# A change to a kernel

A Trainium2 kernel in raw Bass. Each change is traced through the code before it is run; then its result is given, and at the end why.

## The inputs

From the reference program:

~~~python
D_MODEL = 1024
BATCH = 1
SEQ = 512
DEPTH = 1
CHUNK = 64
SG_BLOCK = 128
A_WIDTH = 1024
A_GROUPS = 8
A_GROUP_DIM = A_WIDTH // A_GROUPS
B_WIDTH = 1024
B_GROUPS = 8
CONV_WIDTH = 3
D_FF = 4 * D_MODEL
N_BRANCHES = 2
EPS = 1e-6
IN_COLS = 2 * A_WIDTH + 3 * B_WIDTH + N_BRANCHES * D_MODEL
Q_BLOCK = 128
SB_HEAD_DIM = 64
SB_HEADS = (D_MODEL // 2) // SB_HEAD_DIM
SB_WIDTH = SB_HEADS * SB_HEAD_DIM
GLA_HEADS = 4
GLA_DV = (D_MODEL // 2) // GLA_HEADS
GLA_DK = GLA_DV // 2
GLA_VWIDTH = GLA_HEADS * GLA_DV
GLA_KWIDTH = GLA_HEADS * GLA_DK
GLA_GATE_RANK = 16
GLA_TAU = 16.0
MIX_WIDTH = SB_WIDTH + GLA_VWIDTH
D_FF_2 = 2816
N_MOD = 6
IN_SPLITS = (SB_WIDTH, SB_WIDTH, SB_WIDTH,
             GLA_KWIDTH, GLA_KWIDTH, GLA_VWIDTH,
             GLA_VWIDTH, GLA_GATE_RANK)
IN_WIDTH = sum(IN_SPLITS)
_drawn_inputs = setup_inputs
def setup_inputs(seed=0):
    out = dict(first_inputs(seed))
    for name, value in second_inputs(seed + 1).items():
        if name != "x":
            out[name + "_2"] = value
    return out
def setup_inputs(seed=0):
    import zlib
    import numpy as np
    out = dict(_drawn_inputs(seed))
    spreads = {}
    factors = {'b_gate': 8.0,
     'g_norm1_2': 2.686,
     'g_gla_out_2': 6.492,
     'g_norm2_2': 3.897,
     'b_conv_2': 8.0,
     'g_final_2': 2.878}
    for name, (base, spread) in spreads.items():
        noise = np.random.default_rng([zlib.crc32(name.encode()), seed]).standard_normal(out[name].shape)
        drawn = base * np.exp(spread * noise) if base else spread * noise
        out[name] = __import__('jax').numpy.asarray(drawn.astype(out[name].dtype))
    for name, factor in factors.items():
        out[name] = (out[name] * factor).astype(out[name].dtype)
    return out
~~~

## The kernel

This version passes the check below. Parts that the changes do not touch are left out, as marked.

~~~python
from contextlib import ExitStack
import concourse.bass as bass
from concourse import mybir
P = 128
S = 512
D = 1024
KT = D // P
UNIT = 256
NBLK = S // P
EPS = 1e-6
F2 = 2816
SB_HEADS, SB_DIM = 8, 64
GLA_HEADS, DK, DV, CHUNK = 4, 64, 128, 64
NCH = S // CHUNK
RANK = 16
# ... lines 16 to 28 left out
OPERANDS = [("x0", 8), ("n1", 8), ("u", 8), ("bg", 8), ("pb", 8), ("n2", 8), ("ff", 32), ("n3", 8), ("gla", 4),
            ("n4", 8), ("mlp", 16), ("last", 6)]
MADE = {}
for _name, _n in OPERANDS:
    MADE[_name] = sum(n for _, n in OPERANDS[:len(MADE)])
VALUES = [(name, n) for name, n in OPERANDS if name not in ("x0", "bg", "n2")] + [("final", 8)]
# ... lines 35 to 41 left out
ADA = 3 * P
# ... lines 43 to 45 left out
N_ITEMS = len(ITEMS) * SB_HEADS // HEADS_AT_ONCE
TILE_KINDS = [("v", 4), ("q", 2), ("k", 2), ("gk", 2), ("gv", 4), ("q", 2), ("k", 2), ("gq", 2), ("gg", 4)]
MIX_TILES = []
for _name, _n in TILE_KINDS:
    _seen = sum(kind == _name for kind, _ in MIX_TILES)
    MIX_TILES += [(_name, _seen + m) for m in range(_n)]
MIX_TILE = {kind: t for t, kind in enumerate(MIX_TILES)}
Z_BOUND = 40.0
# ... lines 54 to 70 stand in the diff
        for part in range(PARTS):
            order.append(("part", (t, part * KT // PARTS, (part + 1) * KT // PARTS)))
            order += others.get((t, part), [])
            if shaped:
                order.append(("sp", shaped.pop()))
            step = attend.get((t, part))
            if step is not None:
                if step < N_ITEMS:
                    order.append(("z", step))
                    shaped.append(step)
                if step == 0:
                    order.append(("decayed", 1))
                if 1 <= step <= N_ITEMS:
# ... lines 84 to 90 stand in the diff
    def ends_tile(event):
        return event[0] == "tile" or (event[0] == "part" and event[1][2] == KT)
    order, held, late = [], None, []
    for event in MIXER:
        if event[0] in ("tile", "part"):
            if held is not None:
                order += [held] + late
            held, late = None, []
            if ends_tile(event):
                held = event
        elif held is None or event[0] in ("turn_v", "turn_k", "turn_gv", "turn_o", "z") or event in (("fg", 1), ("fg", 2)):
            order.append(event)
        else:
            late.append(event)
    return order + ([held] if held is not None else []) + late
VECTOR_MIXER = vector_order()
AUX2 = {e: n for n, e in enumerate(e for e in MIXER if e[0] in ("turn_v", "fg", "turn_k", "turn_gv", "kv", "o", "turn_o"))}
def item(m):
    pair, kind = m // len(ITEMS), m % len(ITEMS)
    blocks = [(i, P * i, S - P * i, c0) for i, c0 in ITEMS[kind]]
    return pair, kind, blocks, sum(width for _, _, width, _ in blocks)
def build(nc, a, out):
    ctx = ExitStack()
    with ctx:
# ... lines 115 to 127 left out
        raw = [sb(f"raw{j}", KT * UNIT) for j in range(2)]
# ... lines 129 to 131 left out
        gates = sb("gates", KT * S)
# ... lines 133 to 141 left out
        rms = sb("rms_by_token", 2 * NBLK)
        tA = [sb(f"value{j}", S) for j in range(2)]
        tB = sb("evacuated", 2 * S)
        yb = sb("conv_or_gate", 4 * S)
        shared = sb("ada_or_attention", 6 * S)
        acc = sb("ada_sums", ADA)
# ... lines 148 to 151 left out
        ident = sb("identity", P)
# ... lines 153 to 157 left out
        before = sb("key_before_query", P)
# ... lines 159 to 165 left out
        Z = [two_aux, two_banks]
# ... lines 167 to 188 left out
        X_BANKS = [aux[3], ps[3], ps[2], aux[2]]
# ... lines 190 to 194 left out
        gain_loaded, vec_loaded, late_loaded, ws_loaded, small_loaded = (
            sem(n) for n in ("gain_loaded", "vec_loaded", "late_loaded", "ws_loaded", "small_loaded"))
        x_loaded = [sem(f"x_loaded{c}") for c in range(4)]
        consts, masks_begun = sem("consts"), sem("masks_begun")
        rows_turned, table_kept, ws_turned, ws_kept, x_turned, x_kept = (
            sem(n) for n in ("rows_turned", "table_kept", "ws_turned", "ws_kept", "x_turned", "x_kept"))
# ... lines 201 to 206 left out
        sq_done, sum_added, sq3_done, sum3_added, norm_summed, rms_done, inv_done, norm_spread = (
            sem(n) for n in ("sq_done", "sum_added", "sq3_done", "sum3_added", "norm_summed", "rms_done", "inv_done",
# ... lines 209 to 211 left out
        mixed, mix_biased, tap0, tap1, tap2 = (sem(n) for n in ("mixed", "mix_biased", "tap0", "tap1", "tap2"))
        ada_landed, ada_step, ada_turned, mod_done = (sem(n) for n in ("ada_landed", "ada_step", "ada_turned", "mod_done"))
# ... lines 214 to 217 left out
        g_abs, g_exp, g_log, g_sp, g_cum, g_rest, g_dec, k_dec, g_state, o_sq, g_inv, g_scaled = (
            sem(n) for n in ("g_abs", "g_exp", "g_log", "g_sp", "g_cum", "g_rest", "g_dec", "k_dec", "g_state",
                             "o_sq", "g_inv", "g_scaled"))
        o_sum, o_log = sem("o_sum"), sem("o_log")
        reset_ready, gate_done = sem("reset_ready"), sem("gate_done")
# ... lines 223 to 231 left out
        LAST_K = (F2 - 2 * D) // P
        mixer_columns = [2 * S, 2 * S + UNIT, 0, S, 3 * S + UNIT, 4 * S, 4 * S + UNIT, UNIT, S + UNIT, 3 * S,
                         5 * S, 5 * S + UNIT]
        def gate_columns(part):
            return hi0[:, 0:KT * 2 * RANK].rearrange("p (k e n) -> p k e n", e=2, n=RANK)[:, :, part, :]
# ... lines 237 to 242 left out
        def mix_slot(kind):
            t = MIX_TILE[kind]
            return bank_read[t % 4], MIX_Q + t // 4 + 1
        NORM = {name: n for n, name in enumerate(["n1", "n2", "n3", "between", "n4", "final"])}
# ... lines 247 to 253 left out
        def _(sp):
            xt = a["x"][0].rearrange("(b p) n -> p b n", p=P)
            def load_x(c):
                cs = slice(c * 2 * P, (c + 1) * 2 * P)
                sp.dma_start(gates[:, :].rearrange("p (b n) -> p b n", b=NBLK)[:, :, cs], xt[:, :, cs])\
                  .then_inc(x_loaded[c], 16)
            def unit(q, j, w, row_tile, column, k_tiles=KT):
                if not (isinstance(q, int) and q == 0):
                    sp.wait_ge(w_lo_done, 4 * (q - 1) + 2 * j + 2)
                sp.dma_start(raw[j][:, 0:k_tiles * UNIT].rearrange("p (k n) -> p k n", n=UNIT),
                             rows(w)[:, bass.ds(row_tile, k_tiles), bass.ds(column, UNIT)])\
                  .then_inc(raw_landed[j], 16)
            def columns(q0, w, c0, n=2):
                with sp.Fori(0, n) as i:
# ... lines 268 to 277 stand in the diff
            columns(F["ga"], w_in, 5 * D)
            columns(F["pa"], a["w_proj_a"][0], 0)
            columns(F["cg"], w_in, 3 * D)
            columns(F["xs"], w_in, 4 * D)
            columns(F["bg"], w_in, 2 * D)
            columns(F["gb"], w_in, 6 * D)
            columns(F["pb"], a["w_proj_b"][0], 0)
            columns(F["out"], a["w_out"][0], 0)
            with sp.Fori(0, 4) as c:
                for part in range(2):
                    with sp.Fori(0, 2) as i:
                        q = F["ff"] + 4 * c + 2 * part + i
                        for j in range(2):
                            if part == 0:
                                unit(q, j, a["w_ff1"][0], 0, D * c + 2 * UNIT * i + UNIT * j)
                            else:
                                unit(q, j, a["w_ff2"][0], KT * c, 2 * UNIT * i + UNIT * j)
            for u, c0 in enumerate(mixer_columns):
                unit(MIX_Q + u // 2, u % 2, a["w_in_2"][0], 0, c0)
            columns(F["out2"], a["w_out_2"][0], 0)
            w_up, w_down = a["w_up_2"][0], a["w_down_2"][0]
            with sp.Fori(0, 2) as c:
                with sp.Fori(0, 4) as i:
                    for j in range(2):
                        unit(F["mlp"] + 6 * c + i, j, w_up, 0, D * c + UNIT * i + F2 * j)
                with sp.Fori(0, 2) as i:
                    for j in range(2):
                        unit(F["mlp"] + 6 * c + 4 + i, j, w_down, KT * c, 2 * UNIT * i + UNIT * j)
            for i in range(3):
                for j in range(2):
                    unit(F["last_up"] + i, j, w_up, 0, 2 * D + UNIT * i + F2 * j)
            for i in range(2):
                for j in range(2):
                    unit(F["last_down"] + i, j, w_down, 2 * KT, 2 * UNIT * i + UNIT * j, LAST_K)
            ov = out[0].rearrange("(b p) n -> p b n", p=P)
            gv = gates[:, :].rearrange("p (b n) -> p b n", b=NBLK)
# ... lines 314 to 318 left out
        def _(pool):
            pool.memset(ident[:, :], 0.0).then_inc(masks_begun, 1)
# ... lines 321 to 323 left out
            pool.affine_select(out=ident[:, :], in_=ident[:, :], compare_op=ALU.not_equal, fill=1.0, base=0,
# ... lines 325 to 330 left out
            pool.memset(mean_w, 1.0 / D).then_inc(consts, 1)
# ... lines 332 to 334 left out
            pool.wait_ge(x_loaded[3], 16)
# ... lines 336 to 338 left out
            for part in range(2):
                pool.dma_start(wfg[RANK * part:RANK * (part + 1), :], a["w_fg2_2"][0]).then_inc(small_loaded, 16)
            pool.dma_start(raw_gf[:, :].rearrange("p (k n) -> p k n", n=RANK),
                           rows(a["w_in_2"][0])[:, :, 6 * S:6 * S + RANK]).then_inc(small_loaded, 16)
            with pool.Fori(0, 16) as piece:
                pool.wait_ge(ada_step, 1 + KT * piece)
# ... lines 345 to 353 left out
        def _(pe):
            def stream(q, tiles, op, ready=None, k_tiles=KT, first=0, last=None, free=None, bank=None):
                last = k_tiles if last is None else last
                if first == 0:
                    for k in tiles:
                        pe.wait_ge(w_lo_done, 4 * q + k + 1)
                        if free is not None:
                            pe.wait_ge(*free)
                        elif not (isinstance(q, int) and q == 0):
                            pe.wait_ge(bank_read[k], q)
                a_hi, a_lo = OP[op]
                for kt in range(first, last):
                    if ready is not None:
                        ready(kt)
                    ah, al = a_hi[:, kt * S:(kt + 1) * S], a_lo[:, kt * S:(kt + 1) * S]
                    for k in tiles:
                        wh, wl = w_hi[k][:, kt * P:(kt + 1) * P], w_lo[k][:, kt * P:(kt + 1) * P]
                        dst = ps[k] if bank is None else bank
                        pe.matmul(dst[:, :], wh, ah, start=(kt == 0), stop=False)
                        pe.matmul(dst[:, :], wh, al, start=False, stop=False)
                        mm = pe.matmul(dst[:, :], wl, ah, start=False, stop=(kt == k_tiles - 1))
                        if kt == k_tiles - 1:
                            mm.then_inc(tile_done, 1)
            def stream_quad(q, op, ready, k_tiles=KT):
                stream(q, (0, 1), op, ready, k_tiles)
                for k in (2, 3):
                    stream(q, (k,), op, None, k_tiles)
            def made(base):
                return lambda kt: pe.wait_ge(operand, base + kt + 1)
            def quads(name, op, base, n=2):
                with pe.Fori(0, n) as i:
# ... lines 385 to 390 stand in the diff
                mm.then_inc(ada_turned, 1)
            def quads_and_ada(name, op, base, piece):
                with pe.Fori(0, 2) as i:
                    stream(F[name] + i, (0, 1), op, made(base))
                    ada_turn(piece + i)
                    for k in (2, 3):
                        stream(F[name] + i, (k,), op)
            def turn(dst, src, signal):
                for b in range(NBLK):
                    mm = pe.transpose(dst[:, b * P:(b + 1) * P], src[:, b * P:(b + 1) * P], ident[:, :])
                mm.then_inc(signal, 1)
            def sum_squares(norm):
                if norm == "between":
                    pe.wait_ge(sum_added, summed(norm, 9))
                    for b in range(NBLK):
                        mm = pe.matmul(aux[0][:, b:b + 1], ssum[:, b * P:(b + 1) * P], mean_w, start=True, stop=True)
                    mm.then_inc(norm_summed, 1)
                    return
                if norm == "n3":
                    pe.wait_ge(sum3_added, 8)
                    sums, last = ssum3, sq3[1]
                else:
                    pe.wait_ge(sum_added, summed(norm, 8))
                    sums, last = ssum[:, :], tb(1)
# ... lines 415 to 421 left out
                for b in range(NBLK):
                    mm = pe.matmul(aux[0][:, b:b + 1], last[:, b * P:(b + 1) * P], mean_w, start=False,
                                   stop=(b == NBLK - 1), skip_group_check=True)
                mm.then_inc(norm_summed, 1)
            def spread_rms(norm, bank=1):
                pe.wait_ge(inv_done, NORM[norm] + 1)
                for b in range(NBLK):
                    mm = pe.matmul(aux[bank][:, b * P:(b + 1) * P],
                                   rms[:, NBLK + b:NBLK + b + 1].to_broadcast([P, P]), ident[:, :], start=True, stop=True)
                mm.then_inc(norm_spread, 1)
# ... lines 432 to 446 stand in the diff
                    mm = pe.transpose(aux[2 + g // 4][:, g % 4 * P:(g % 4 + 1) * P], ws_rows[:, g * P:(g + 1) * P],
                                      ident[:, :])
                mm.then_inc(ws_turned, 1)
            def v_turn(n):
                pe.wait_ge(v_gelu, n + 1)
                if n >= 2:
                    pe.wait_ge(v_kept, n - 1)
                turn(aux[n % 2], tb(n % 2), v_turned)
            def mix(g):
                if g == 0:
                    pe.wait_ge(ws_kept, 3)
                    pe.wait_ge(v_normed, NBLK)
                if g == 2:
                    pe.wait_ge(ws_kept, 3)
                    pe.wait_ge(table_kept, 3)
                if g >= 4:
                    pe.wait_ge(mix_biased, g - 3)
                for b in range(NBLK):
# ... lines 465 to 481 stand in the diff
                    v_turn(6)
                    v_turn(7)
                if n == 1:
                    pe.wait_ge(late_loaded, 9 * 16)
                    for g, r in ((1, 78), (2, P), (3, 3 * F2T - P + F2T)):
                        mm = pe.transpose(aux[2][:, g * P:g * P + r], vec_rows[0:r, g * P:(g + 1) * P], ident[0:r, 0:r])
                    mm.then_inc(rows_turned, 1)
# ... lines 489 to 492 left out
            quads_and_ada("ga", 0, MADE["n1"], 0)
            quads_and_ada("pa", 1, MADE["u"], 2)
            quads_and_ada("cg", 0, MADE["n1"], 4)
            quads("xs", 0, MADE["n1"])
            quads_and_ada("bg", 0, MADE["n1"], 6)
            quads_and_ada("gb", 0, MADE["n1"], 8)
            quads("pb", 1, MADE["bg"])
            quads("out", 0, MADE["pb"])
            def ff_quad(c, part, i, piece=None):
                base = MADE["n2"] if part == 0 else MADE["ff"] + KT * c
                q = F["ff"] + 4 * c + 2 * part + i
                stream(q, (0, 1), 1 - part, made(base))
                if piece is not None:
                    ada_turn(piece)
                for k in (2, 3):
                    stream(q, (k,), 1 - part)
            def first_ff_quad():
                q = F["ff"]
                stream(q, (0, 1), 1, made(MADE["n2"]), first=0, last=3)
                sum_squares("n2")
                stream(q, (0, 1), 1, made(MADE["n2"]), first=3, last=6)
                spread_rms("n2")
                stream(q, (0, 1), 1, made(MADE["n2"]), first=6)
                for k in (2, 3):
                    stream(q, (k,), 1)
# ... lines 518 to 531 left out
            spread_rms("n3")
# ... lines 533 to 536 left out
            def turn_into_aux2(src):
                for b in range(NBLK):
                    mm = pe.transpose(aux[2][:, b * P:(b + 1) * P], src[:, b * P:(b + 1) * P], ident[:, :])
                return mm
            def low_rank():
                pe.wait_ge(gf_lo, 1)
                for kt in range(KT):
# ... lines 544 to 546 left out
                    mm = pe.matmul(aux[2][0:RANK, :], hi0[:, c0:c0 + RANK], lo1[:, kt * S:(kt + 1) * S],
                                   start=False, stop=(kt == KT - 1), skip_group_check=True)
                return mm
            def chunk_products(r):
                pair, par = r // 2, r % 2
                half = slice(par * CHUNK, (par + 1) * CHUNK)
                for b in range(NBLK):
                    for e in range(2):
                        h = 2 * pair + e
                        mm = pe.matmul(aux[2][e * DK:(e + 1) * DK, b * P:(b + 1) * P],
# ... lines 557 to 559 left out
            def read_states(r):
                pair, first = r // 2, r % 2 * NCH // 2
                for m in range(NCH // 2):
                    c = first + m
                    st = (pair * NCH + c) * DV
                    for e in range(2):
                        part = slice(e * DK, (e + 1) * DK)
                        mm = pe.matmul(aux[2][part, m * DV:(m + 1) * DV], gq[pair][part, c * CHUNK:(c + 1) * CHUNK],
# ... lines 568 to 571 left out
            for event in MIXER:
# ... lines 573 to 584 left out
                elif kind == "turn_v":
                    pe.wait_ge(*mix_slot(("v", n)))
                    fill(event, lambda: turn_into_aux2(tb(n % 2)))
                elif kind == "turn_gv":
                    pe.wait_ge(*mix_slot(("gv", n)))
# ... lines 590 to 596 left out
                elif kind == "turn_k":
                    pe.wait_ge(k_dec, n + 1)
# ... lines 599 to 601 left out
                elif kind == "o":
                    pe.wait_ge(g_state, (NCH - 1) * (n // 2 + 1))
                    pe.wait_ge(*mix_slot(("gq", n // 2)))
# ... lines 605 to 607 left out
                elif kind == "z":
                    pair, which, blocks, width = item(n)
                    if which == 0:
                        pe.wait_ge(*mix_slot(("k", pair)))
# ... lines 612 to 614 left out
                    for i, t0, cols, c0 in blocks:
                        for e in range(HEADS_AT_ONCE):
                            part = slice(e * SB_DIM, (e + 1) * SB_DIM)
                            mm = pe.matmul(Z[n % 2][:, e * S + c0:e * S + c0 + cols], k_t[part, t0:t0 + P], q_t[part, t0:S],
                                           start=(c0 == 0), stop=True, skip_group_check=True)
                    mm.then_inc(z_done, 1)
                elif kind == "tri":
# ... lines 622 to 629 left out
                    for e in range(HEADS_AT_ONCE):
# ... lines 631 to 635 left out
                        mm = pe.matmul(zb[:, e * S + P:e * S + P + cols], neg_one[:, :], old,
                                       start=False, stop=True, skip_group_check=True)
                    mm.then_inc(tri_done, 1)
                elif kind == "pv":
                    pair, which, blocks, width = item(n)
                    pe.wait_ge(w_masked, n + 1)
                    if n == 0:
                        pe.wait_ge(aux2_read, AUX2[("turn_v", 3)] + 1)
                        pe.wait_ge(x_kept, 2 * KT)
                    if which == 0 and pair > 0:
                        pe.wait_ge(attn_lo, pair)
                    for i, t0, cols, c0 in blocks:
                        for e in range(HEADS_AT_ONCE):
                            h = HEADS_AT_ONCE * pair + e
                            mm = pe.matmul(aux[3][e * SB_DIM:(e + 1) * SB_DIM, t0:S],
# ... lines 651 to 653 left out
                    mm.then_inc(pv_done, 1)
            def mixer_made(kt):
                if kt < 4:
                    pe.wait_ge(attn_lo, kt + 1)
                else:
                    pe.wait_ge(operand, MADE["gla"] + kt - 3)
# ... lines 660 to 676 left out
            for i in range(2):
                q = F["last_down"] + i
                stream(q, (0, 1), 0, made(MADE["last"]), LAST_K)
                if i == 1:
                    turn_out(3)
                for k in (2, 3):
                    stream(q, (k,), 0, None, LAST_K)
# ... lines 684 to 688 left out
        def _(act):
            def weights(q, k, k_tiles=KT):
                if k % 2 == 0:
                    act.wait_ge(raw_landed[k // 2], 16 * (q + 1))
                if not (isinstance(q, int) and q == 0):
                    act.wait_ge(tile_done, 4 * (q - 1) + k + 1)
                src = raw[k // 2][:, 0:k_tiles * UNIT].rearrange("p (k n) -> p k n", n=UNIT)
                act.activation(w_hi[k][:, 0:k_tiles * P].rearrange("p (k n) -> p k n", n=P),
                               src[:, :, k % 2 * P:(k % 2 + 1) * P], ACT.Copy).then_inc(w_hi_done, 1)
# ... lines 698 to 705 left out
            def norm(name, op, shift=None, meanwhile=None, preload=True):
# ... lines 707 to 709 left out
                act.activation(rms[:, 0:NBLK], aux[0][:, 0:NBLK], ACT.Sqrt,
                               bias=eps_sq if name == "n3" else epsc[:, :]).then_inc(rms_done, 1)
                if meanwhile is not None:
                    meanwhile()
                if op is not None:
                    for n in range(KT):
                        act.wait_ge(value, VALUED[name] + n + 1)
                        round_operand(op, n, tA[n % 2][:, :], None if shift is None else mod[:, shift + n:shift + n + 1])
# ... lines 718 to 729 left out
            act.wait_ge(consts, 8)
            act.wait_ge(table_kept, 1)
            def scale_x(d):
                act.wait_ge(x_kept, d + 1)
                act.activation(tile(hi1, d), tile(x, d), ACT.Copy, scale=col(C_NMIX + d)).then_inc(act_hi, 1)
            for d in range(2):
                scale_x(d)
            for k in range(2):
# ... lines 738 to 743 stand in the diff
                act.activation(tB[:, :], gates[:, b * D:(b + 1) * D], ACT.Square,
                               accum_out=stat[:, b:b + 1]).then_inc(x_sumsq, 1)
# ... lines 746 to 753 stand in the diff
            keep_rms("n1")
            def round_normed(n):
                act.wait_ge(value, VALUED["n1"] + n + 1)
                round_operand(0, n, normed[n % 2])
            round_normed(0)
            for n in range(8):
                q, k = n // 4, n % 4
                act.wait_ge(bank_read[k], q + 1)
                if n >= 2:
                    act.wait_ge(v_turned, n - 1)
                act.activation(tb(n % 2), tA[n % 2][:, :], ACT.Gelu).then_inc(v_gelu, 1)
                weights(q + 1, k)
# ... lines 766 to 778 left out
            for n in range(8):
                q, k = F["u"] + n // 4, n % 4
                if n == 1:
                    act.wait_ge(v_kept, 8)
                    for b in range(NBLK):
                        if b > 0:
                            act.wait_ge(v_sumsq, b)
                        act.activation(tB[:, :], kept[:, b * D:(b + 1) * D], ACT.Square,
                                       accum_out=stat[:, b:b + 1]).then_inc(v_sumsq, 1)
                    act.wait_ge(v_sumsq, NBLK)
                    act.activation(stat[:, NBLK:2 * NBLK], stat[:, 0:NBLK], ACT.Sqrt, bias=epsc[:, :],
                                       scale=1.0 / D).then_inc(v_rms, 1)
                    act.wait_ge(table_kept, 2)
# ... lines 792 to 794 left out
                    act.activation(cvec[:, :], col(C_C, KT), ACT.Silu).then_inc(c_ready, 1)
                act.wait_ge(tile_done, 4 * q + k + 1)
                act.activation(tile(gates, n), ps[k][:, :], ACT.Gelu).then_inc(bank_read[k], 1)
                weights(q + 1, k)
                if n >= 3:
                    act.wait_ge(value, VALUED["u"] + n - 2)
                    round_operand(1, n - 3, tA[(n - 3) % 2][:, :])
            for n in range(5, 8):
                act.wait_ge(value, VALUED["u"] + n + 1)
                round_operand(1, n, tA[n % 2][:, :])
            def phase(name, work, n=2):
                with act.Fori(0, n) as i:
                    for k in range(4):
# ... lines 808 to 810 left out
                        weights(q + 1, k)
# ... lines 812 to 819 left out
            def scale_last_tap(n, q, k):
                act.wait_ge(bank_read[k], q + 1)
                act.activation(tile(gates, n), tA[k % 2][:, :], ACT.Copy, scale=col(C_CONV + 2 * KT + n)).then_inc(tap0, 1)
# ... lines 823 to 839 left out
            phase("cg", lambda n, q, k: act.activation(tile(gates, n), ps[k][:, :], ACT.Copy).then_inc(bank_read[k], 1))
# ... lines 841 to 847 left out
            def first_layer(c):
                with act.Fori(0, 2) as i:
                    for k in range(4):
                        q = F["ff"] + 4 * c + i
                        weights(q + 1, k)
                        n = KT * c + 4 * i + k
                        act.wait_ge(operand, MADE["ff"] + n - 1)
                        act.wait_ge(bank_read[k], q + 1)
                        act.activation(tA[k % 2][:, :], tb(k % 2), ACT.Square).then_inc(value, 1)
                        act.wait_ge(value, VALUED["ff"] + n + 1)
                        round_operand(0, 4 * i + k, tA[k % 2][:, :])
            def second_layer(c):
                with act.Fori(0, 2) as i:
                    for k in range(4):
                        weights(F["ff"] + 4 * c + 2 + i + 1, k)
# ... lines 863 to 868 left out
            for n in range(KT):
# ... lines 870 to 875 left out
                if n < KT - 1:
                    weights(q + 1, k)
            act.wait_ge(small_loaded, 64)
            def low_rank_weights():
                act.activation(gate_columns(0), raw_gf[:, :].rearrange("p (k n) -> p k n", n=RANK),
                               ACT.Copy).then_inc(gf_hi, 1)
                weights(MIX_Q, 3)
            norm("n3", 1, 0, low_rank_weights, preload=False)
            for event in MIXER:
                kind, n = event
                if kind == "part":
# ... lines 887 to 889 left out
                if kind == "tile":
                    q, k = MIX_Q + n // 4, n % 4
                    what, m = MIX_TILES[n]
                    src = ps[n % 2][:, :]
                    if n == 2:
                        norm("between", None)
                        act.preload_act_table_set("natural_log_exp_and_others")
                    act.wait_ge(tile_done, 4 * q + k + 1)
                    if what in ("v", "gv"):
                        if m >= 2:
                            act.wait_ge(aux2_filled, AUX2[("turn_" + what, m - 2)] + 1)
                        act.activation(tb(m % 2), src, ACT.Copy).then_inc(bank_read[k], 1)
                    elif what == "q":
                        act.activation(tile(gates, m), src, ACT.Copy, scale=SB_DIM ** -0.5).then_inc(bank_read[k], 1)
                    elif what == "k":
                        act.activation(tile(gates, 4 + m), src, ACT.Copy).then_inc(bank_read[k], 1)
                    elif what == "gq":
                        act.activation(gq[m], src, ACT.Copy, scale=DK ** -0.5).then_inc(bank_read[k], 1)
                    elif what == "gk":
                        act.activation(gk[m], src, ACT.Copy).then_inc(bank_read[k], 1)
# ... lines 910 to 922 stand in the diff
                    act.activation(gate_e[p], gate_e[p], ACT.Exp, scale=-1.0).then_inc(g_exp, 1)
                    act.wait_ge(g_exp, p + 1)
                    act.activation(gate_e[p], gate_e[p], ACT.Ln, bias=one).then_inc(g_log, 1)
                elif kind == "decayed":
                    p = n
                    act.wait_ge(g_rest, p + 1)
                    act.activation(decay[:, p * NCH:(p + 1) * NCH], gate_e[p][:, CHUNK - 1:S:CHUNK], ACT.Exp,
# ... lines 930 to 940 left out
                elif kind == "gated":
# ... lines 942 to 960 left out
            for n in range(KT):
                q, k = F["out2"] + n // 4, n % 4
                square_x("n4")(n, q, k)
                if n < KT - 1:
                    weights(q + 1, k)
            norm("n4", 1, 3 * KT, lambda: weights(F["mlp"], 3), preload=False)
            def up_tile(q, k, val, n, conv_count, silu_count, value_count):
                ct = val if k < 2 else F2T // 2 + val
                act.activation(yb[:, k * S:(k + 1) * S], ps[k][:, :], ACT.Identity, bias=col(C_BCONV + ct),
                               scale=col(C_WCONV + 2 * F2T + ct)).then_inc(tap0, 1)
                return ct
            def up(q, i, c0, value_base, k_next=KT):
                for k in range(4):
                    act.wait_ge(tile_done, 4 * q + k + 1)
                    up_tile(q, k, c0 + k % 2, None, None, None, None)
                    weights(q + 1, k, k_next)
                    if k >= 2:
                        act.wait_ge(bank_read[k], q + 1)
                        act.activation(tb(k - 2), yb[:, k * S:(k + 1) * S], ACT.Silu).then_inc(silu_done, 1)
# ... lines 980 to 1006 left out
            act.wait_ge(inv_done, NORM["final"] + 1)
            act.wait_ge(out_kept, KT)
            for b in range(2):
                act.activation(out_rows[:, b, :], out_rows[:, b, :], ACT.Copy,
                               scale=rms[:, NBLK + b:NBLK + b + 1]).then_inc(act_scaled, 1)
        @block.vector
        def _(dve):
            def weights(q, k, k_tiles=KT):
                dve.wait_ge(w_hi_done, 4 * q + k + 1)
                src = raw[k // 2][:, 0:k_tiles * UNIT].rearrange("p (k n) -> p k n", n=UNIT)
                dve.tensor_tensor(w_lo[k][:, 0:k_tiles * P].rearrange("p (k n) -> p k n", n=P),
                                  src[:, :, k % 2 * P:(k % 2 + 1) * P],
                                  w_hi[k][:, 0:k_tiles * P].bitcast(F32).rearrange("p (k n) -> p k n", n=P),
                                  ALU.subtract).then_inc(w_lo_done, 1)
            def rest(op, n, src, made_before, shift=None, settle=True):
                dve.wait_ge(act_hi, made_before + 1)
                hi, lo = tile(OP[op][0], n).bitcast(F32), tile(OP[op][1], n)
                if shift is None:
                    dve.tensor_tensor(lo, src, hi, ALU.subtract).then_inc(operand, 1)
                else:
                    dve.scalar_tensor_tensor(out=lo, in0=src, scalar=shift, in1=hi, op0=ALU.add,
                                             op1=ALU.subtract).then_inc(operand, 1)
                if settle:
                    dve.wait_ge(operand, made_before + 1)
# ... lines 1031 to 1037 left out
            def invert_rms(name, meanwhile=None):
                dve.wait_ge(rms_done, NORM[name] + 1)
                dve.reciprocal(rms[:, NBLK:2 * NBLK], rms[:, 0:NBLK]).then_inc(inv_done, 1)
# ... lines 1041 to 1043 left out
            def norm(name, op, gain, shift=None, meanwhile=None):
                invert_rms(name, meanwhile)
                def split(n):
                    rest(op, n, tA[n % 2][:, :], MADE[name] + n, None if shift is None else mod[:, shift + n:shift + n + 1])
                for n in range(KT):
                    if op is None and n >= 2:
                        dve.wait_ge(out_turned, n - 1)
                    dve.scalar_tensor_tensor(out=tA[n % 2][:, :], in0=tile(x, n), scalar=gain(n), in1=aux[1][:, :],
# ... lines 1052 to 1055 left out
                    split(KT - 1)
            dve.wait_ge(rows_turned, 1)
            dve.tensor_copy(table[:, 0:KT], aux[1][:, 0:KT]).then_inc(table_kept, 1)
            dve.wait_ge(table_kept, 1)
            def keep_x(d):
                dve.wait_ge(x_turned, d + 1)
                dve.tensor_copy(tile(x, d), X_BANKS[d % 4][:, :]).then_inc(x_kept, 1)
            def split_scaled_x(d):
# ... lines 1064 to 1085 stand in the diff
                    dve.wait_ge(rms_kept, 1)
                if n >= 2:
                    dve.wait_ge(v_gelu, n - 1)
                dve.tensor_tensor(tA[n % 2][:, :], ps[n % 4][:, :], spread[:, :], ALU.mult).then_inc(bank_read[n % 4], 1)
            def make_n1(n):
                dve.scalar_tensor_tensor(out=normed[n % 2], in0=tile(x, n), scalar=col(C_NMIX + n), in1=spread[:, :],
                                         op0=ALU.mult, op1=ALU.mult).then_inc(value, 1)
# ... lines 1093 to 1105 left out
            def mixed_value(g):
                if g == 0:
                    dve.wait_ge(small_loaded, 64)
                dve.wait_ge(mixed, g + 1)
                bias = mixb[:, g * P:(g + 1) * P].unsqueeze(1).to_broadcast([P, NBLK, P])
                dve.scalar_tensor_tensor(out=tA[g % 2][:, :].rearrange("p (b n) -> p b n", b=NBLK),
                                         in0=aux[g % 4][:, :].rearrange("p (b n) -> p b n", b=NBLK),
                                         scalar=col(C_NV + g), in1=bias, op0=ALU.mult, op1=ALU.add).then_inc(mix_biased, 1)
# ... lines 1114 to 1120 stand in the diff
                if n < KT - 1:
                    make_n1(n + 1)
                if n >= 2:
                    scale_v(n)
                weights(n // 4 + 1, n % 4)
                if n >= 1:
                    keep_v(n - 1)
            for n in range(8):
                q, k = F["u"] + n // 4, n % 4
                if n == 0:
                    keep_v(7)
                if n == 1:
                    dve.wait_ge(v_rms, 1)
                    dve.reciprocal(stat[:, 2 * NBLK:3 * NBLK], stat[:, NBLK:2 * NBLK]).then_inc(v_inv, 1)
                    dve.wait_ge(v_inv, 1)
                    for b in range(NBLK):
                        dve.tensor_scalar(kept[:, b * D:(b + 1) * D], kept[:, b * D:(b + 1) * D],
                                          stat[:, 2 * NBLK + b:2 * NBLK + b + 1], None, ALU.mult).then_inc(v_normed, 1)
                weights(q + 1, k)
                if n == 2:
# ... lines 1141 to 1152 stand in the diff
                    dve.wait_ge(ada_turned, piece + 1)
                for kt in kts:
                    src = ada_raw[:, kt * ADA:(kt + 1) * ADA]
                    if kt == 0:
                        dve.tensor_scalar(acc[:, :], src, cvec[:, kt:kt + 1], None, ALU.mult).then_inc(ada_step, 1)
                    else:
                        dve.wait_ge(ada_step, 1 + KT * piece + kt)
                        dve.scalar_tensor_tensor(out=acc[:, :], in0=src, scalar=cvec[:, kt:kt + 1], in1=acc[:, :],
                                                 op0=ALU.mult, op1=ALU.add).then_inc(ada_step, 1)
            ADA_PART = {1: range(0, 4), 2: range(4, KT)}
            def quad(name, i, work, after, piece=None, all_weights=True):
                for k in range(4):
# ... lines 1165 to 1170 left out
                    if all_weights or k < 3:
                        weights(q + 1, k)
# ... lines 1173 to 1186 left out
            def to_value(n, k):
                return tA[k % 2][:, :]
            def taps(n, q, k):
                z, y = tA[k % 2], gates
# ... lines 1191 to 1197 left out
            def gate_conv(n, q, k):
                dve.wait_ge(tap2, n + 1)
                product(to_value, lambda m: tile(gates, m))(n, q, k)
            def add_kept(n, q, k):
                dve.wait_ge(bank_read[k], q + 1)
                dve.tensor_tensor(tA[k % 2][:, :], tA[k % 2][:, :], tile(kept, n), ALU.add).then_inc(value, 1)
                rest(0, n, tA[k % 2][:, :], MADE["pb"] + n)
# ... lines 1205 to 1208 left out
            phase("pa", product(lambda n, k: tile(kept, n), lambda n: tile(gates, n)), piece=2)
# ... lines 1210 to 1215 left out
            def split_x(n):
                dve.wait_ge(act_hi, MADE["n2"] + n + 1)
# ... lines 1218 to 1309 left out
            for event in VECTOR_MIXER:
# ... lines 1311 to 1315 left out
                if kind == "tile":
# ... lines 1317 to 1319 left out
                    if 2 <= n < 6:
                        for d in range(2 * n - 4, 2 * n - 2):
                            dve.scalar_tensor_tensor(out=tile(x, d), in0=tile(x, d), scalar=col(C_NFIN + d),
                                                     in1=aux[3][:, :], op0=ALU.mult, op1=ALU.mult).then_inc(x_kept, 1)
# ... lines 1324 to 1331 left out
                elif kind == "k_dec":
                    dve.wait_ge(g_dec, 2 * n + 2)
                    dve.wait_ge(*mix_slot(("gk", n)))
                    dve.tensor_tensor(gate_y[n], gk[n], gate_y[n], ALU.mult).then_inc(k_dec, 1)
# ... lines 1336 to 1375 left out
                elif kind == "gated":
                    dve.wait_ge(g_scaled, 2 * (n // 2 + 1))
                    dve.wait_ge(aux2_read, AUX2[("turn_o", n // 2 * 2 + 1)] + 1)
                    dve.wait_ge(gate_done, n // 2 + 1)
                    if n == 2:
                        dve.wait_ge(tri_done, N_ITEMS)
                    dve.tensor_tensor(scaled[n], scaled[n], yb[:, n * S:(n + 1) * S], ALU.mult).then_inc(value, 1)
# ... lines 1383 to 1458 left out
            for i in range(2):
                for k in range(4):
# ... lines 1461 to 1467 left out
                    dve.tensor_scalar(tA[k % 2][:, :], tile(x, n), col(C_GFIN + n), None, ALU.mult).then_inc(value, 1)
# ... lines 1469 to 1471 left out
            dve.wait_ge(rms_done, NORM["final"] + 1)
            dve.reciprocal(rms[:, NBLK:2 * NBLK], rms[:, 0:NBLK]).then_inc(inv_done, 1)
            dve.wait_ge(inv_done, NORM["final"] + 1)
# ... lines 1475 to 1496 left out
~~~

## The check

Each version is built for the chip and then run in the instruction-level simulator with its race detector on. The run must end, and the outputs must be finite and agree with the reference within bounds. A version can fail by a data race, a semaphore race, a deadlock, NaN or inf, wrong values, a read of memory that it has not written, or a refusal by the build. The simulator fills memory that was never written with NaN and refuses most reads of bytes that still belong to an earlier tile.

## Change 1, to the kernel above

~~~diff
--- before.py
+++ after.py
@@ -54,17 +54,18 @@
 def mixer_schedule():
     attend = {(8, 0): 0, (9, 0): 1, (10, 1): 2, (11, 2): 3, (13, 0): 4, (14, 2): 5, (17, 0): 6, (17, 3): 7, (18, 3): 8,
               (19, 3): 9, (20, 3): 10, (21, 3): 11, (22, 3): 12, (23, 3): 13}
-    others = {(9, 2): [("k_dec", 0)], (9, 3): [("turn_k", 0)], (10, 2): [("k_dec", 1)], (10, 3): [("turn_k", 1)],
+    others = {(9, 0): [("k_dec", 0)], (9, 3): [("turn_k", 0)], (10, 0): [("k_dec", 1)], (10, 3): [("turn_k", 1)],
               (11, 1): [("turn_gv", 0)], (12, 1): [("turn_gv", 1)], (13, 1): [("turn_gv", 2)], (14, 1): [("turn_gv", 3)],
               (15, 0): [("kv", 0)], (15, 2): [("kv", 1)], (16, 0): [("kv", 2)], (16, 2): [("kv", 3)],
-              (22, 2): [("gated", 0), ("gated", 1)]}
+              (22, 1): [("silu", 0)], (23, 1): [("gated", 0), ("gated", 1)]}
     for n in range(4):
         for part, kind in enumerate(("o", "ms", "unit", "turn_o")):
-            others[19 + n, part] = [(kind, n)] + others.get((19 + n, part), [])
+            at = (23, 3) if (kind, n) == ("turn_o", 3) else (19 + n, part)
+            others[at] = [(kind, n)] + others.get(at, [])
     order = [("tile", 0)]
     for t in range(1, 4):
         order += [("tile", t), ("turn_v", t - 1)]
-    order += [("tile", 4), ("turn_v", 3), ("fg", 0), ("tile", 5), ("fg", 1), ("tile", 6), ("fg", 2), ("decayed", 0),
+    order += [("part", (4, 0, 6)), ("turn_v", 3), ("part", (4, 6, KT)), ("fg", 0), ("tile", 5), ("fg", 1), ("tile", 6), ("fg", 2), ("decayed", 0),
               ("tile", 7)]
     shaped = []
     for t in range(8, 24):
@@ -84,7 +85,7 @@
                     order.append(("tri", step - 1))
                 if step >= 2:
                     order.append(("pv", step - 2))
-    order += [("gated", 2), ("gated", 3)]
+    order += [("silu", 1), ("gated", 2), ("gated", 3)]
     return order
 MIXER = mixer_schedule()
 def vector_order():
@@ -268,10 +269,11 @@
                     for j in range(2):
                         unit(q0 + i, j, w, 0, c0 + 2 * UNIT * i + UNIT * j)
             w_in = a["w_in"][0]
-            for j in range(2):
-                load_x(2 * j)
-                load_x(2 * j + 1)
-                unit(0, j, w_in, 0, D + UNIT * j)
+            load_x(0)
+            unit(0, 0, w_in, 0, D)
+            for c in range(1, 4):
+                load_x(c)
+            unit(0, 1, w_in, 0, D + UNIT)
             for j in range(2):
                 unit(1, j, w_in, 0, D + 2 * UNIT + UNIT * j)
             columns(F["u"], w_in, 0)
@@ -385,6 +387,7 @@
                     stream_quad(F[name] + i, op, made(base))
             def ada_turn(piece):
                 pe.wait_ge(ada_step, 1 + KT * piece)
+                pe.wait_ge(mix_biased, KT)
                 for m in range(3):
                     mm = pe.matmul(aux[3][:, bass.ds(3 * piece + m, 1)], acc[:, m * P:(m + 1) * P], one,
                                    start=True, stop=True)
@@ -432,15 +435,17 @@
             pe.wait_ge(consts, 8)
             pe.wait_ge(gain_loaded, 16)
             pe.transpose(aux[1][:, 0:KT], vec_rows[0:KT, 0:P], ident[0:KT, 0:KT]).then_inc(rows_turned, 1)
-            for d in range(KT):
-                if d % 2 == 0:
-                    pe.wait_ge(x_loaded[d // 2], 16)
-                if d >= 4:
-                    pe.wait_ge(x_kept, d - 3)
-                for b in range(NBLK):
-                    mm = pe.transpose(X_BANKS[d % 4][:, b * P:(b + 1) * P],
-                                      gates[:, b * D + d * P:b * D + (d + 1) * P], ident[:, :])
-                mm.then_inc(x_turned, 1)
+            def turn_x(c):
+                pe.wait_ge(x_loaded[c], 16)
+                for d in (2 * c, 2 * c + 1):
+                    if d >= 4:
+                        pe.wait_ge(x_kept, d - 3)
+                    for b in range(NBLK):
+                        mm = pe.transpose(X_BANKS[d % 4][:, b * P:(b + 1) * P],
+                                          gates[:, b * D + d * P:b * D + (d + 1) * P], ident[:, :])
+                    mm.then_inc(x_turned, 1)
+            turn_x(0)
+            turn_x(1)
             def turn_spatial_weights():
                 pe.wait_ge(ws_loaded, 16)
                 for g in range(8):
@@ -465,17 +470,22 @@
                     mm = pe.matmul(aux[g % 4][:, b * P:(b + 1) * P], kept[:, b * D + g * P:b * D + (g + 1) * P],
                                    mixw[:, g * P:(g + 1) * P], start=True, stop=True)
                 mm.then_inc(mixed, 1)
-            stream(0, (0, 1), 1, made(MADE["x0"]), first=0, last=7)
+            for kt in range(2):
+                stream(0, (0, 1), 1, made(MADE["x0"]), first=kt, last=kt + 1)
+                turn_x(2 + kt)
+            stream(0, (0, 1), 1, made(MADE["x0"]), first=2)
             pe.wait_ge(vec_loaded, 6 * 16)
             pe.wait_ge(table_kept, 1)
             pe.transpose(aux[0][:, 0:80], vec_rows[0:80, 0:P], ident[0:80, 0:80]).then_inc(rows_turned, 1)
-            spread_rms("n1")
-            stream(0, (0, 1), 1, made(MADE["x0"]), first=7)
             turn_spatial_weights()
-            pe.wait_ge(table_kept, 2)
             for n in range(2, 8):
                 stream(n // 4, (n % 4,), 1)
-                v_turn(n - 2)
+                if n == 2:
+                    spread_rms("n1")
+                    pe.wait_ge(table_kept, 2)
+                else:
+                    v_turn(n - 3)
+            v_turn(5)
             for n in range(8):
                 stream(F["u"] + n // 4, (n % 4,), 0, made(MADE["n1"]) if n == 0 else None)
                 if n == 0:
@@ -738,6 +748,8 @@
                 weights(0, k)
             for d in range(2, KT):
                 scale_x(d)
+            for k in (2, 3):
+                weights(0, k)
             for b in range(NBLK):
                 if b > 0:
                     act.wait_ge(x_sumsq, b)
@@ -746,8 +758,6 @@
             act.wait_ge(x_sumsq, NBLK)
             act.activation(rms[:, 0:NBLK], stat[:, 0:NBLK], ACT.Sqrt, bias=epsc[:, :], scale=1.0 / D).then_inc(rms_done, 1)
             act.preload_act_table(ACT.Gelu)
-            for k in (2, 3):
-                weights(0, k)
             def keep_rms(name):
                 act.wait_ge(norm_spread, NORM[name] + 1)
                 act.activation(spread[:, :], aux[1][:, :], ACT.Copy).then_inc(rms_kept, 1)
@@ -910,13 +920,13 @@
                     else:
                         act.activation(yb[:, m * S:(m + 1) * S], src, ACT.Copy).then_inc(bank_read[k], 1)
                     weights(q + 1, k)
-                    if what == "gg" and m % 2 == 1:
-                        for g in (m - 1, m):
-                            act.wait_ge(*mix_slot(("gg", g)))
-                        y = yb[:, (m - 1) * S:(m + 1) * S]
-                        act.activation(y, y, ACT.Silu).then_inc(gate_done, 1)
-                        if m == 1:
-                            act.preload_act_table_set("natural_log_exp_and_others")
+                elif kind == "silu":
+                    for g in (2 * n, 2 * n + 1):
+                        act.wait_ge(*mix_slot(("gg", g)))
+                    y = yb[:, 2 * n * S:2 * (n + 1) * S]
+                    act.activation(y, y, ACT.Silu).then_inc(gate_done, 1)
+                    if n == 0:
+                        act.preload_act_table_set("natural_log_exp_and_others")
                 elif kind == "fg" and n > 0:
                     p = n - 1
                     act.wait_ge(g_abs, p + 1)
@@ -1064,22 +1074,23 @@
                 dve.wait_ge(act_hi, MADE["x0"] + d + 1)
                 dve.scalar_tensor_tensor(out=tile(lo1, d), in0=tile(x, d), scalar=col(C_NMIX + d),
                                          in1=tile(hi1, d).bitcast(F32), op0=ALU.mult, op1=ALU.subtract).then_inc(operand, 1)
-            for d in range(3):
+            for d in range(2):
                 keep_x(d)
-                if d >= 1:
-                    split_scaled_x(d - 1)
+            for d in range(2):
+                split_scaled_x(d)
             for k in range(2):
                 weights(0, k)
-            for d in range(3, KT):
+            for d in range(2, KT):
                 keep_x(d)
-                split_scaled_x(d - 1)
+                if d >= 3:
+                    split_scaled_x(d - 1)
             split_scaled_x(7)
-            dve.wait_ge(rms_done, 1)
-            dve.reciprocal(rms[:, NBLK:2 * NBLK], rms[:, 0:NBLK]).then_inc(inv_done, 1)
             for k in (2, 3):
                 weights(0, k)
             dve.wait_ge(rows_turned, 2)
             dve.tensor_copy(table[:, KT:80], aux[0][:, KT:80]).then_inc(table_kept, 1)
+            dve.wait_ge(rms_done, 1)
+            dve.reciprocal(rms[:, NBLK:2 * NBLK], rms[:, 0:NBLK]).then_inc(inv_done, 1)
             def scale_v(n):
                 dve.wait_ge(tile_done, n + 1)
                 if n == 0:
@@ -1114,7 +1125,8 @@
                 dve.wait_ge(mix_biased, g + 1)
                 dve.wait_ge(bank_read[g % 4], F["u"] + g // 4 + 1)
                 dve.tensor_tensor(tA[g % 2][:, :], tA[g % 2][:, :], tile(gates, g), ALU.mult).then_inc(value, 1)
-                rest(1, g, tA[g % 2][:, :], MADE["u"] + g)
+                if g >= 1:
+                    rest(1, g - 1, tA[(g - 1) % 2][:, :], MADE["u"] + g - 1)
             make_n1(0)
             for n in range(8):
                 rest(0, n, normed[n % 2], MADE["n1"] + n)
@@ -1141,12 +1153,13 @@
                     dve.wait_ge(rows_turned, 3)
                     dve.tensor_copy(table[:, 128:206], aux[2][:, 128:206])
                     dve.tensor_copy(table[:, 256:432], aux[2][:, 256:432]).then_inc(table_kept, 1)
+                    dve.memset(acc[:, :], 0.0).then_inc(ada_step, 1)
                 if n >= 3:
                     mixed_value(n - 3)
             for g in range(5, 8):
                 mixed_value(g)
+            rest(1, 7, tA[1][:, :], MADE["u"] + 7)
             dve.wait_ge(table_kept, 3)
-            dve.memset(acc[:, :], 0.0).then_inc(ada_step, 1)
             def ada(piece, kts):
                 if kts[0] == 0:
                     dve.wait_ge(ada_landed, 16 * (piece + 1))
~~~

### Trace

1. The diff in order:
- Schedule: `k_dec` moves to (9,0)/(10,0), `silu` events appear, `gated` 0/1 move to (23,1), and `turn_o` 3 moves to (23,3).
- Tile 4 becomes parts (4,0,6) and (4,6,8) around `turn_v` 3; `silu` 1 comes before `gated` 2/3.
- SP: x chunks and raw units are loaded in another order (`x_loaded`, `raw_landed`).
- PE: `ada_turn` waits `mix_biased` (aux[3]). `turn_x` is interleaved with stream 0 (aux[3], ps[3], ps[2], aux[2]). `spread_rms("n1")` and the v turns come later (aux[0], aux[1]).
- ACT: weights(0,2..3) come before the squares; Silu becomes its own event (yb, `gate_done`).
- DVE: x keep/split order changes, the reciprocal is later, `rest(1, ·)` is deferred by one (tA, `operand`), and the `acc` memset is earlier (`ada_step`).

2. Can the PE start deadlock? PE does turn_x(0) and turn_x(1), so `x_turned` is 4 with d=0..3 in aux3, ps3, ps2, aux2. Stream kt=0 waits `w_lo_done` 1 and 2, and `operand` 1. DVE runs keep_x(0), keep_x(1), split 0, split 1, then weights(0,0) and (0,1). ACT gives `act_hi` after `x_kept` 1 and 2, and raw[0] follows load_x(0) on SP. None of these needs `x_turned` 5, so kt=0 runs.

3. turn_x(2): d=4 waits `x_kept` 1 for aux3, and d=5 waits 2 for ps3. Stream kt=1 needs `operand` 2, already made. turn_x(3): d=6 waits 3 for ps2, and d=7 waits 4 for aux2. DVE keep_x(2) and keep_x(3) need only `x_turned` 3 and 4. keep_x(4) needs 5, which turn_x(2) supplies. The open sums lie in ps0 and ps1, so neither these writes nor their bank clears touch them.

4. Does the split stream keep its counts? The calls are [0,1), [1,2), [2,8). Only kt=0 has `start`, and only kt=7 increments `tile_done`, once for each of k=0,1. DVE splits: 0, 1, then at d=3..7 splits 2..6, then 7. That is eight increments of `operand` in order.

5. Are ps2, ps3, aux2 and aux3 free afterwards? The stream from kt=2 waits `operand` 8. Split 7 waits `act_hi` 8, and ACT's last scale waited `x_kept` 8, so all eight bank reads are complete before tile 2 and `turn_spatial_weights`.

6. Weights and rms. ACT emits `w_hi_done` in order k=0,1,2,3, now before Square. DVE emits weights 2 and 3, the table copy on `rows_turned` 2, then waits `rms_done` 1. PE reaches `spread_rms` after tile 2, which needs `w_lo_done` 3, already issued before that DVE wait. `rows_turned` 2 comes from PE earlier still. No cycle.

7. aux[0][KT:80] is read by the copy that raises `table_kept` to 2, and PE waits 2 before v_turn(0). aux[1] is overwritten by the spread after `table_kept` 1. v_turn(1) waits `v_gelu` 2, behind `keep_rms`: DVE waits `rms_kept` 1 before it makes tA for the first gelu. Both banks are safe.

8. Lookahead of the v turns, now one tile later. gelu(2) waits `v_turned` 1, which is v_turn(0) after stream 3. Stream 3 needs `w_lo_done` 4, which is available. Stream 4 needs `w_lo_done` 5 and `bank_read[0]` 1, and DVE trip 0 has no `keep_v`. Stream 5 needs DVE trip 1's weights, which precede keep_v(0). Stream 6 needs trip 2: scale_v(2) needs `v_gelu` 1, and gelu(2) has `v_turned` 1. Stream 7 needs trip 3: gelu(3) waits `v_turned` 2, and v_turn(1) precedes. v_turn(4) waits `v_gelu` 5 and `v_kept` 3; gelu(4) waits `v_turned` 3. v_turn(5) waits `v_gelu` 6 and `v_kept` 4. Turns 6 and 7 follow in u's trip 0. Every turn finds its producer earlier.

9. Deferred rest: may tA be overwritten too soon? mixed_value(0) fills tA[0]. mixed_value(1) fills tA[1], then rest(0) waits `act_hi` for operand 0 and settles. mixed_value(2) then writes tA[0], with ACT's read and DVE's read both complete. In the middle, mixed_value(5) ends in rest(4) from tA[0], before mixed_value(6). The last is `rest(1, 7, tA[1][:, :], MADE["u"] + 7)`. ACT rounds operand g on `value` alone, which comes before the DVE wait, so there is neither a race nor a cycle.

10. The earlier `acc` memset raises `ada_step` to 1 while mixing still runs. PE's first `ada_turn` would otherwise meet aux[3] still holding mix 7; `pe.wait_ge(mix_biased, KT)` closes that, since mix_biased 8 is the last read. The first ada product on `acc` waits `ada_landed`, which Pool starts after `ada_step` 1, and `ada_turned`.

11. Does the Pool load, released earlier, overwrite anything live? vec_rows has been read by `rows_turned` 3, and ws_rows was turned before that on PE, whose matmuls complete in order. Whether `mixw` or `mixb` shares bytes with `ada_raw` stands in left-out lines. `ada_raw` needs KT*ADA = 3072 columns, exactly `shared`'s 6*S. No printed line puts a live buffer there.

12. Mixer, tile 4. The vector order skips a part that does not end a tile: tile 3, turn_v 3, then (4,6,8) as tile 4, then fg 0, the same sequence as before. On PE the transposes go to aux[2] between kt 5 and 6 of another bank's sum, after `mix_slot(("v", 3))`. The handler lines for parts are left out; parts already serve tiles 8..23.

13. k_dec. gk0 is tile 8 and gk1 is tile 9. At (9,0) the held tile 8 has been flushed on DVE, and the printed waits on `g_dec` 2 and bank_read[0] guard gk and gate_y. `decayed` 1 is issued at (8,0), before k_dec 1 needs `g_dec` 4. Tile 9's evacuation does not depend on DVE work after (10,0).

14. Silu. gg0..3 are tiles 20..23. silu 0 at (22,1) follows ACT's copies, waits both slots, and gives `gate_done` 1; gated 0/1 at (23,1) wait it. silu 1 precedes gated 2/3, which wait `gate_done` 2. Only ACT has work for `silu` in the printed lines.

15. turn_o 3 at (23,3): unit 3 is at (22,2), and no other aux[2] event lies between them. `AUX2` is recomputed from the order, so its counts follow. The vector order takes turn_o before held tile 23, whose PE work needs no later DVE work. gated 2 waits aux2_read for turn_o 3.

16. Nothing followed here reaches a failure. The riskiest access is the first `ada_turn` into aux[3], closed by the added `mix_biased` wait; the leftover doubt is aliasing under the earlier Pool load. The forecast is a pass.

Verdict before the run: it passes the check (chance of passing: 82 in 100).

### Result

The version passed the check. It also gave the right result on a Trainium2 chip.

## Why change 1 passed

A near version failed with a data race:

~~~text
RaceCondition: Single-core race (core 0)
WRITE(ada_or_attention) without proper synchronization with prior op WRITE(ada_or_attention) that updates late_loaded to 16, but this WRITE only waited on late_loaded >= 0. Both are SDMA packets (numbered per (queue, engine) ring, over the whole run, in the order their producers registered them): prior is packets on HWDGE queue of Activation (qActDynamicHW) engines 0,1,2,3,4,5,6,7,8,9,10,11,12,13,14,15 (#7 on engine 0); current is packets on SWDGE queue 0 (qPoolDynamic) engines 0,1,2,3,4,5,6,7,8,9,10,11,12,13,14,15 (#5 on engine 0): different DMA queues, and nothing but a waited semaphore orde [cut]
[cut]
~~~

From that version to this one:

~~~diff
--- before.py
+++ after.py
@@ -1141,5 +1141,4 @@
                 q, k = F["u"] + n // 4, n % 4
                 if n == 0:
-                    dve.memset(acc[:, :], 0.0).then_inc(ada_step, 1)
                     keep_v(7)
                 if n == 1:
@@ -1155,4 +1154,5 @@
                     dve.tensor_copy(table[:, 128:206], aux[2][:, 128:206])
                     dve.tensor_copy(table[:, 256:432], aux[2][:, 256:432]).then_inc(table_kept, 1)
+                    dve.memset(acc[:, :], 0.0).then_inc(ada_step, 1)
                 if n >= 3:
                     mixed_value(n - 3)
~~~

The easiest break is the earlier `dve.memset(acc[:, :], 0.0).then_inc(ada_step, 1)`. Its increment meets `pool.wait_ge(ada_step, 1 + KT * piece)` at piece 0, after which Pool's DMA (body left out) writes `ada_or_attention`. The near version's message says that an Activation-queue DMA signalling `late_loaded` writes that buffer too, and that Pool's DMA was ordered behind `late_loaded >= 0` only. The message does not name the tile; `vec_rows` is likely.

In the near version the memset stands in trip n == 0, before DVE has waited on anything that implies those loads. Here it stands in n == 2, behind `dve.wait_ge(rows_turned, 3)`. PE raises `rows_turned` to 3 only after `pe.wait_ge(late_loaded, 9 * 16)` and the three transposes from `vec_rows`. So `late_loaded` 144 leads to `rows_turned` 3, then `ada_step` 1, then Pool's DMA: both the earlier writes and those reads are over. The Trainium skill's DMA page gives the rule: DMAs on different queues are unordered, and only a waited full completion count orders them. The kernel before the change had the memset after the same wait.

The earlier step also lets `ada_turn` become ready before mixing ends; `pe.wait_ge(mix_biased, KT)` keeps it off aux[3] until all eight mixing results, which share four banks, are read.

The trace in hindsight. The forecast was right. Step 11 came nearest: "vec_rows has been read by `rows_turned` 3" is the closing chain. It spoke of reads only, though, and never followed `late_loaded` 9 * 16 = 144 from the other DMA queue to Pool's write, which is what the near version lost. Step 10 correctly closed aux[3] with `mix_biased` 8. Step 11 left the aliasing of `shared` to unseen lines, and step 12 rested on the left-out part handlers. The pass settles both doubts for this version: the run on the chip gave the right result, and the race detector found no conflict over `shared`.

To carry over. When an instruction whose increment releases a DMA is moved earlier, list the waits it now precedes and check that the chain still includes the full completion count of every earlier DMA, from any queue, into the same bytes, as well as the last reads of them.
